# A change to a kernel

A Trainium2 kernel in raw Bass. Each change is traced through the code before it is run; then its result is given, and at the end why.

## The inputs

From the reference program:

~~~python
D_MODEL = 1024
BATCH = 1
SEQ = 1024
DEPTH = 2
DEC_BATCH = 1
DEC_SEQ = 32
PAST_LEN = 512
CHUNK = 64
CONV_W = 4
A_HEADS = 8
A_DK = 128
A_DV = 128
A_QK = A_HEADS * A_DK
A_VW = A_HEADS * A_DV
A_CONV_CH = 2 * A_QK + A_VW
B_HEADS = 16
B_HD = 64
B_W = B_HEADS * B_HD
BAND_CHUNKS = 8
BAND_ROWS = BAND_CHUNKS * CHUNK
MAX_REL = 128
C_HEADS = 8
C_DK = 128
C_DV = 256
C_QK = C_HEADS * C_DK
C_VW = C_HEADS * C_DV
GATE_RANK = 16
GATE_TAU = 16.0
GLA_BLOCK = 16
MEM_LEN = 256
M_HEADS = 4
M_HD = 128
M_W = M_HEADS * M_HD
EPS = 1e-6
L0_SPLITS = (A_CONV_CH, A_HEADS, A_HEADS, A_VW, B_W, B_W, B_W, B_W)
L1_SPLITS = (C_QK, C_QK, C_VW, GATE_RANK, C_VW)
L0_IN = sum(L0_SPLITS)
L1_IN = sum(L1_SPLITS)
kernel_name = 'hybrid_streaming_encoder_step'
~~~

The reference program's inputs, by name, type and shape:

~~~text
x_prompt: float32 [1, 1024, 1024]
x_sample: float32 [1, 32, 1024]
mem_prompt: float32 [1, 256, 1024]
state_l0_gdn_conv: float32 [1, 3, 3072]
state_l0_gdn: float32 [1, 8, 128, 128]
cache_l0_band_k: float32 [1, 512, 16, 64]
cache_l0_band_v: float32 [1, 512, 16, 64]
cache_l0_mem_k: float32 [1, 256, 4, 128]
cache_l0_mem_v: float32 [1, 256, 4, 128]
state_l1_gla: float32 [1, 8, 128, 256]
cache_l1_mem_k: float32 [1, 256, 4, 128]
cache_l1_mem_v: float32 [1, 256, 4, 128]
l0_norm_g: float32 [1024]
l0_w_in: float32 [1024, 8208]
l0_conv_w: float32 [4, 3072]
l0_a_log: float32 [8]
l0_dt_bias: float32 [8]
l0_a_onorm_g: float32 [128]
l0_b_q_g: float32 [64]
l0_b_k_g: float32 [64]
l0_b_rel_bias: float32 [16, 257]
l0_w_out: float32 [2048, 1024]
l0_mnorm_g: float32 [1024]
l0_mem_norm_g: float32 [1024]
l0_w_mkv: float32 [1024, 1024]
l0_mk_g: float32 [128]
l0_w_mq: float32 [1024, 1024]
l0_mq_g: float32 [128]
l0_w_mo: float32 [512, 1024]
l1_norm_g: float32 [1024]
l1_w_in: float32 [1024, 6160]
l1_w_gate_up: float32 [16, 1024]
l1_gate_bias: float32 [1024]
l1_c_onorm_g: float32 [256]
l1_w_out: float32 [2048, 1024]
l1_mnorm_g: float32 [1024]
l1_mem_norm_g: float32 [1024]
l1_w_mkv: float32 [1024, 1024]
l1_mk_g: float32 [128]
l1_w_mq: float32 [1024, 1024]
l1_mq_g: float32 [128]
l1_w_mo: float32 [512, 1024]
~~~

## The kernel

This version passes the check below. Parts that the changes do not touch are left out, as marked.

~~~python
import math
from contextlib import ExitStack
import concourse.bass as bass
from concourse import mybir
F32 = mybir.dt.float32
ACT = mybir.ActivationFunctionType
ALU = mybir.AluOpType
AX = mybir.AxisListType
ds = bass.ds
D = 1024
KD = D // 128
NP, NS = 1024, 32
NTOK = NP + NS
TILES = 9
PAD = TILES * 128
CHUNK = 64
# ... lines 17 to 22 left out
NEG = -1e30
# ... lines 24 to 38 left out
def load_ahead(sp, loads):
    for buf, src, loaded in loads:
        sp.dma_start(buf, src).then_inc(loaded, 16)
# ... lines 42 to 56 left out
def turn_input(nc, ident, ones, eps, x_in, xT, gain, hT, ahead):
    with ExitStack() as ctx:
        def sb(n, shape):
            return ctx.enter_context(nc.sbuf_tensor("turn_" + n, shape, F32))
# ... lines 61 to 76 left out
        with nc.Block() as block:
# ... lines 78 to 108 left out
            def _(act):
                act.dma_start(g[:, :], gain.rearrange("(k p) -> p k", p=128), allow_slow_non_contiguous=True).then_inc(g_ld, 16)
                act.preload_act_table_set("natural_log_exp_and_others")
                def turned(t):
# ... lines 113 to 115 left out
                    act.activation(xT[:, :, cols(t)], TX[:, t % 2, :, 0:rows(t)], ACT.Copy).then_inc(x_act, 1)
                act.wait_ge(consts, 1)
                for t in range(TILES):
# ... lines 119 to 125 left out
                    act.activation(rs[0:r, t:t + 1], rs[0:r, t:t + 1], ACT.Exp, scale=-0.5).then_inc(rs_ok, 1)
# ... lines 127 to 130 left out
            def _(pool):
                pool.memset(ident[:, :], 0.0).then_inc(cleared, 1)
# ... lines 133 to 157 left out
H_A = 8
GC = 384
LEVELS = 6
# ... lines 161 to 165 left out
def gdn(nc, ident, ones, eps, hT, W, w_ld, w_in, conv_w, conv_state, a_log, dt_bias, onorm_g, state_in,
        gate_rows, o_dram, conv_p, conv_s, state_p, state_s, mem, mem_layers, mem_T, xT, xT_dram, OF, S3, ahead):
    with ExitStack() as ctx:
        def sb(name, shape):
            return ctx.enter_context(nc.sbuf_tensor("gdn_" + name, shape, F32))
# ... lines 171 to 175 left out
        causal = sb("causal", [128, 128])
        level = sb("level", [128, LEVELS, 128])
# ... lines 178 to 181 left out
        U = sb("U", [128, 3, 3 + NP + 3 + CHUNK])
        zraw = sb("zraw", [128, NTOK])
        conv = sb("conv", [128, 3, NP + 3 + CHUNK])
        act3 = sb("act3", [128, 3, PAD])
        zs = xT[:, 7, 0:NTOK]
        GB = sb("GB", [128, PAD])
        EG = sb("EG", [128, PAD])
        dec = xT[:, 0, :].rearrange("p (t n) -> p t n", n=128)
# ... lines 190 to 195 stand in the diff
        KR = xT[:, 4, :].rearrange("p (t n) -> p t n", n=128)
        KE = xT[:, 5, :].rearrange("p (t n) -> p t n", n=128)
        KZ = sb("KZ", [128, 2, TILES, 128])
# ... lines 199 to 202 left out
        tap = sb("tap", [128, NP + 3 + CHUNK])
        cwv = sb("cwv", [128, 7])
        Ub = sb("Ub", [128, 2, 128])
        S, Sn = S3[:, 0:2, :], S3[:, 2, :]
# ... lines 207 to 210 left out
        gn = sb("gn", [128, TILES])
        kss, qss, kin, rk, cc, negc, epsq = (sb(n, [128, TILES]) for n in ("kss", "qss", "kin", "rk", "cc", "negc", "epsq"))
# ... lines 213 to 216 left out
        P3 = ctx.enter_context(nc.psum_tensor("gdn_P3", [128, 3, 512], F32))
        X3 = ctx.enter_context(nc.psum_tensor("gdn_X3", [128, 3, 512], F32))
# ... lines 219 to 236 left out
        p_step, tok_done, st_g, x_st, o_padded = sem("p_step"), sem("tok_done"), sem("st_g"), sem("x_st"), sem("o_padded")
# ... lines 238 to 241 left out
        gb_ld = sem("gb_ld")
# ... lines 243 to 248 left out
        next_g, diffs, dec_ok = sem("next_g"), sem("diffs"), sem("dec_ok")
        kk_done, qk_done, at_ok, qk_ok = sem("kk_done"), sem("qk_done"), sem("at_ok"), sem("qk_ok")
        masked, tt_ok, tm_ok = sem("masked"), sem("tt_ok"), sem("tm_ok")
        v_done, v_out, x_done = sem("v_done"), sem("v_out"), sem("x_done")
# ... lines 253 to 263 left out
        FILL_NEXT = {"turn": 8, "k": 4, "q": 4, "qk": 3, "v": 3, "level": 3, "chain": 2, "ws": 2, "su": 1}
        FILL_LAST = {"turn": 4, "k": 4, "q": 4, "qk": 3, "v": 3, "level": 2, "chain": 2, "ws": 2, "su": 0}
        PROJ_ENDS = [8 * (m + 1) for m in range(12)]
        MEM_ENDS = [16 * x + 12 + 4 * m for x in range(4) for m in range(2)]
        def places(fill):
            def steps_at(place, n=0):
# ... lines 270 to 274 left out
                if place == "level":
                    return at + fill["level"] * n
                at += fill["level"] * LAST + fill["chain"]
                return at + (fill["ws"] + fill["su"]) * n
# ... lines 279 to 284 stand in the diff
            return col[:, 3 * g:3 * g + 3].unsqueeze(2).broadcast_to([128, 3, 128])
        def chunk(c):
            t, a = (c // 2, c % 2)
            return t, a, slice(64 * a, 64 * a + 64), slice(64 - 64 * a, 128 - 64 * a)
# ... lines 289 to 294 stand in the diff
                def load_w(n, j, col):
# ... lines 296 to 301 stand in the diff
                    sp.dma_start(state_s[ds(h, 1), :, :].rearrange("o d v -> d (o v)"), Sn[:, :]).then_inc(st_s, 16)
                def store_tails(h):
                    sp.wait_ge(tail_out, h + 1)
                    for j in (1, 2, 0):
                        col = h * 128 + 1024 * j
                        sp.dma_start(conv_p[:, ds(col, 128)], tailsT[3 * j:3 * j + 3, :]).then_inc(st_tail, 16)
                        sp.dma_start(conv_s[:, ds(col, 128)], tailsT[9 + 3 * j:12 + 3 * j, :]).then_inc(st_tail, 16)
                def store_out(h):
                    sp.wait_ge(o_fin, h * 3 + 3)
                    sp.dma_start(o_dram[ds(h * 128, 128), 0:NP], OF[:, 0:NP]).then_inc(st_o, 16)
                    sp.dma_start(o_dram[ds(h * 128, 128), NP:NTOK], OF[:, NP:NTOK]).then_inc(st_o, 16)
# ... lines 313 to 329 left out
                sp.dma_start(alog[:, :], a_log.unsqueeze(1)).then_inc(ld_small, 16)
                sp.dma_start(dtb[:, :], dt_bias.unsqueeze(1)).then_inc(ld_small, 16)
                sp.dma_start(onorm[:, :], onorm_g.unsqueeze(1)).then_inc(ld_small, 16)
# ... lines 333 to 339 left out
                for k in range(KD):
                    sp.dma_start(xT_dram[128 * k:128 * k + 128, :], xT[:, k, 0:NTOK]).then_inc(x_st, 16)
                sp.dma_start(sall[:, :, :], state_in.rearrange("h d v -> d h v")).then_inc(ld_state, 16)
                next_w(0, 0)
                next_w(0, 1)
                sp.wait_ge(d_step, 5)
# ... lines 346 to 351 stand in the diff
                for l in range(2):
                    for m in range(2):
                        sp.dma_start(mem_T[l].rearrange("(k p) t -> p k t", p=128)[:, :, 128 * m:128 * m + 128],
# ... lines 355 to 358 left out
                with sp.Fori(1, H_A - 1) as h:
# ... lines 360 to 401 left out
            def _(pe):
# ... lines 403 to 440 left out
                def head(h, more, before):
# ... lines 442 to 454 left out
                    for g in range(3):
                        for t in range(3):
                            c = 384 * g + 128 * t
                            mm = pe.transpose(X3[:, g, 128 * t:128 * t + 128], act3[:, 1, c:c + 128], ident[:, :])
                        mm.then_inc(k_turn, 1)
                    wait(pe, o_add, h * TILES)
                    for g in range(3):
# ... lines 462 to 470 stand in the diff
                    for g in range(3):
                        pe.wait_ge(k_rows, h * 3 + g + 1)
                        for t in range(3):
                            c = 384 * g + 128 * t
                            mm = pe.transpose(X3[:, g, 128 * t:128 * t + 128], act3[:, 0, c:c + 128], ident[:, :])
                        mm.then_inc(q_turn, 1)
                    fill(FILL["qk"])
                    for g in range(3):
                        pe.wait_ge(q_sq, h * 3 + g + 1)
                        for t in range(3):
                            c = 384 * g + 128 * t
                            mm = pe.matmul(X3[:, g, 128 * t:128 * t + 128], act3[:, 1, c:c + 128], act3[:, 0, c:c + 128],
# ... lines 483 to 486 left out
                    for g in range(3):
                        pe.wait_ge(qk_ok, h * 3 + g + 1)
                        for t in range(3):
                            c = 384 * g + 128 * t
                            mm = pe.transpose(X3[:, g, 128 * t:128 * t + 128], act3[:, 2, c:c + 128], ident[:, :])
                        mm.then_inc(v_turn, 1)
                    pe.wait_ge(tails_ok, h * 2 + 2)
                    pe.transpose(X3[0:18, 2, GC:GC + 128], tails[:, :], ident[:, :]).then_inc(v_turn, 1)
                    for l in range(1, LEVELS):
                        for g in range(3):
# ... lines 497 to 504 stand in the diff
                            pe.wait_ge(v_out, h * 15 + 3 * (l - 1) + g + 1)
                            if l == 1:
                                pe.wait_ge(vb_ok, h * 3 + g + 1)
# ... lines 508 to 515 stand in the diff
                    for g in range(3):
                        pe.wait_ge(tt_ok, h * 18 + 3 * LAST + g + 1)
                        for t in range(3 * g, 3 * g + 3):
                            mm = pe.matmul(P3[:, g, 128 * (t - 3 * g):128 * (t - 3 * g) + 128], KE[:, t, :], TT[:, t, :],
                                           start=True, stop=True)
                        mm.then_inc(w_done, 1)
                        for t in range(3 * g, 3 * g + 3):
                            mm = pe.matmul(X3[:, g, 128 * (t - 3 * g):128 * (t - 3 * g) + 128], TT[:, t, :], VB[:, t, :],
# ... lines 524 to 529 left out
                    for c in range(N):
                        t, a, P, _ = chunk(c)
# ... lines 532 to 548 left out
                        pe.matmul(X3[:, 2, 0:128], KZ[:, a, t, :], Ub[:, t % 2, :], start=True, stop=True).then_inc(su_done, 1)
                        if ends_tile(c):
# ... lines 551 to 554 left out
                            pe.matmul(P3[:, t % 2, 0:128], QK[:, t, :], Ub[:, t % 2, :], start=True, stop=True).then_inc(o_done, 1)
# ... lines 556 to 591 left out
                for q, (row, p0) in enumerate(((G, 0), (beta, 32), (eg, 0), (egl, 0))):
                    for t in range(TILES):
                        c = (q * TILES + t) * H_A
                        bank = pb if p0 else px
                        mm = pe.transpose(bank[:, c:c + H_A], row[:, 128 * t:128 * t + 128], ident[p0:p0 + H_A, p0:p0 + H_A])
                mm.then_inc(tok_done, 1)
                first_tile(8)
# ... lines 599 to 605 stand in the diff
            @block.scalar
            def _(act):
                def proj_copy(n, m):
# ... lines 609 to 613 left out
                    else:
# ... lines 615 to 620 left out
                        if c0 + w > NP:
                            w = NP - c0
                            act.activation(dst[:, 0:w], pj[:, m % 2, 0:w], ACT.Copy)
                            dst = U[:, j, 6 + NP:6 + NTOK]
                            act.activation(dst, pj[:, m % 2, w:w + NS], ACT.Copy).then_inc(proj_out, 1)
                            return
                    act.activation(dst, pj[:, m % 2, 0:w], ACT.Copy).then_inc(proj_out, 1)
                def mem_copy(i):
# ... lines 629 to 632 left out
                        act.wait_ge(tails_ok, H_A * 2)
                    else:
                        act.wait_ge(mk_st[m], 16 * x)
# ... lines 636 to 642 stand in the diff
                    FILL = FILL_NEXT if more else FILL_LAST
                    steps_at = places(FILL)
                    def jobs(steps):
# ... lines 646 to 650 left out
                    def silu_of(j, sem, value):
                        act.wait_ge(sem, value)
                        act.activation(act3[:, j, 0:NP], conv[:, j, 0:NP], ACT.Silu).then_inc(silu, 1)
                        act.activation(act3[:, j, NP:CW], conv[:, j, NP + 3:], ACT.Silu).then_inc(silu, 1)
# ... lines 655 to 676 left out
                    for g in range(3):
                        act.wait_ge(q_turn, h * 3 + g + 1)
                        for t in range(3):
                            s = act.activation(VV[:, 3 * g + t, :], X3[:, g, 128 * t:128 * t + 128], ACT.Square,
                                               accum_out=qss[:, 3 * g + t:3 * g + t + 1])
                        s.then_inc(q_sq, 1)
                    act.preload_act_table_set("natural_log_exp_and_others")
                    wait(act, vb_ok, h * 3)
# ... lines 685 to 691 stand in the diff
                    for l in range(1, LEVELS):
                        for g in range(3):
# ... lines 694 to 700 stand in the diff
                        act.activation(WQ[:, 3 * g:3 * g + 3, 0:4:3, :],
                                       P3[:, g, 0:GC].rearrange("p (t s n) -> p t s n", t=3, s=2), ACT.Copy).then_inc(w_out, 1)
                    jobs(steps_at("chain", 0))
                    act.wait_ge(q_sq, h * 3 + 3)
                    for c in range(N):
                        t, a, P, X = chunk(c)
                        act.wait_ge(ws_done, h * N + c + 1)
                        act.activation(OI[P, t, :], X3[X, c % 2, 0:128], ACT.Copy).then_inc(inter_ok, 1)
                        jobs(steps_at("chain", c + 1) - FILL["su"])
                        if c % 2 == 0 and c:
                            u = t - 1
                            act.wait_ge(o_add, h * TILES + u + 1)
                            act.activation(VV[:, u, :], OI[:, u, :], ACT.Square, accum_out=oss[:, u:u + 1]).then_inc(o_sq, 1)
                        if c in (8, 14):
# ... lines 715 to 718 left out
                            act.activation(rs[:, 3 * g:3 * g + 3], rs[:, 3 * g:3 * g + 3], ACT.Exp, scale=-0.5).then_inc(o_rs, 1)
# ... lines 720 to 728 left out
                    act.activation(rs[:, 6:9], rs[:, 6:9], ACT.Exp, scale=-0.5).then_inc(o_rs, 1)
# ... lines 730 to 734 left out
                act.activation(alog[:, :], alog[:, :], ACT.Exp).then_inc(a_step, 1)
# ... lines 736 to 742 left out
                act.activation(e[:, 0:NTOK], e[:, 0:NTOK], ACT.Exp, scale=-1.0).then_inc(a_step, 1)
# ... lines 744 to 746 left out
                act.activation(b[:, 0:NTOK], ab[32:32 + H_A, 0:NTOK], ACT.Exp, scale=-1.0).then_inc(a_step, 1)
# ... lines 748 to 751 left out
                act.activation(beta[:, 0:NTOK], b[:, 0:NTOK], ACT.Exp, scale=-1.0).then_inc(a_step, 1)
                proj_copy(0, 4)
                act.wait_ge(ld_mem, 64)
                act.wait_ge(x_st, KD * 16)
# ... lines 756 to 761 left out
                act.activation(mss[:, 1, :], mss[:, 1, :], ACT.Exp, scale=-0.5).then_inc(m_rs, 1)
                proj_copy(0, 5)
                act.wait_ge(m_rs, 1)
                for m in range(2):
                    act.activation(M[m], M[m], ACT.Copy, scale=mss[:, 1, m:m + 1]).then_inc(m_scaled, 1)
                proj_copy(0, 6)
                act.wait_ge(d_step, 5)
                act.activation(eg, G, ACT.Exp).then_inc(a_step, 1)
                proj_copy(0, 7)
                act.wait_ge(d_step, 6)
                act.activation(egl, egl, ACT.Exp).then_inc(a_step, 1)
# ... lines 773 to 779 left out
                with act.Fori(1, H_A - 1) as h:
# ... lines 781 to 783 left out
            def _(dve):
                def next_gates(n):
                    wait(dve, diffs, n * TILES)
                    dve.tensor_copy(gn[:, :], tok[:, ds(n, 1), 0, :].rearrange("p o t -> p (o t)")).then_inc(next_g, 1)
# ... lines 788 to 795 stand in the diff
                    dve.wait_ge(o_turn, h * 3 + g + 1)
                    dve.wait_ge(silu_z, h + 1)
                    if g == 0:
                        wait(dve, st_o, h * 32)
                    dve.scalar_tensor_tensor(OF[:, c0:c0 + w], P3[:, 2, 0:w], onorm[:, 0:1], zs[:, c0:c0 + w],
                                             ALU.mult, ALU.mult).then_inc(o_fin, 1)
                def head(h, more, before):
                    wait(dve, params, h * 5)
                    dve.tensor_copy(cwc[:, :, :], taps[:, :, :].rearrange("p (j h) s -> p h j s", j=3)[:, ds(h, 1), :, :]
                                    .rearrange("p o j s -> p (o j) s")).then_inc(params, 1)
                    wait(dve, kz_ok, h * 6)
                    dve.tensor_copy(cur[:, :, :], tok[:, ds(h, 1), 1:3, :].rearrange("p o q t -> p (o q) t")).then_inc(params, 1)
                    for a in range(2):
                        P = slice(64 * a, 64 * a + 64)
                        dve.tensor_copy(cz[P, a, :], tok[P, ds(h, 1), 3, :].rearrange("p o t -> p (o t)")).then_inc(params, 1)
# ... lines 811 to 838 left out
                    dve.tensor_tensor(cc[:, :], cur[:, 0, :], kin[:, :], ALU.mult).then_inc(k_coef, 1)
                    dve.wait_ge(k_coef, h * 4 + 3)
                    wait(dve, masked, h * 18)
                    for g in range(3):
# ... lines 843 to 864 stand in the diff
                        dve.tensor_tensor(g3(VB, g), p3(X3, g), by_token(rk, g), ALU.mult).then_inc(vb_ok, 1)
                    wait(dve, st_tail, h * 96)
                    dve.tensor_copy(tailsT[:, :], X3[0:18, 2, GC:GC + 128]).then_inc(tail_out, 1)
# ... lines 868 to 877 stand in the diff
                    dve.wait_ge(q_eps, h * 2 + 1)
                    dve.tensor_scalar(epsq[:, :], epsq[:, :], EPS * 128.0, None, ALU.mult).then_inc(q_eps, 1)
                    for g in range(3):
                        dve.wait_ge(u0_done, h * 3 + g + 1)
                        dve.tensor_tensor(g3(CU, g), p3(X3, g), by_token(cc, g), ALU.mult).then_inc(cu_ok, 1)
# ... lines 883 to 894 left out
                    for c in range(N):
                        t, a, P, _ = chunk(c)
# ... lines 897 to 914 left out
                        if ends_tile(c):
                            dve.wait_ge(o_done, h * TILES + t + 1)
                            dve.wait_ge(inter_ok, h * N + c + 1)
                            dve.tensor_tensor(OI[:, t, :], OI[:, t, :], P3[:, t % 2, 0:128], ALU.add).then_inc(o_add, 1)
# ... lines 919 to 943 left out
                step(dve.tensor_tensor(egl[:, :].rearrange("p (c n) -> p c n", n=CHUNK), last,
                                       G[:, :].rearrange("p (c n) -> p c n", n=CHUNK), ALU.subtract))
                dve.wait_ge(x_st, KD * 16)
# ... lines 947 to 949 left out
                for m in range(2):
                    for r in range(2):
                        dve.wait_ge(m_turn, 2 * m + r + 1)
                        for l in range(2):
                            dve.tensor_tensor(mT[l][m][:, 4 * r:4 * r + 4, :], X3[:, 2 - r, :].rearrange("p (k n) -> p k n", k=4),
                                              mg[:, l, 4 * r:4 * r + 4].unsqueeze(2).broadcast_to([128, 4, 128]),
                                              ALU.mult).then_inc(m_ok, 1)
                dve.wait_ge(tok_done, 1)
                places_of = tok[:, :, :, :].rearrange("p h q t -> p q t h")
                by_place = [bank[:, 0:4 * TILES * H_A].rearrange("p (q t h) -> p q t h", q=4, t=TILES) for bank in (px, pb)]
# ... lines 960 to 966 stand in the diff
                head(0, True, False)
                with dve.Fori(1, H_A - 1) as h:
# ... lines 969 to 972 left out
            def _(pool):
# ... lines 974 to 977 left out
                pool.memset(fresh[:, :].rearrange("p (c n) -> p c n", n=CHUNK)[:, :, 0:1], 0.0).then_inc(cleared, 1)
                pool.memset(GB[:, CW:PAD], 0.0)
                pool.memset(act3[:, :, CW:PAD], 0.0)
                pool.memset(U[:, :, 0:3], 0.0)
                pool.memset(U[:, :, NP + 6 + NS:], 0.0).then_inc(padded, 1)
                pool.memset(causal[:, :], 0.0).then_inc(p_step, 1)
                pool.memset(level[:, :, :], 0.0).then_inc(p_step, 1)
                pool.wait_ge(p_step, 2)
                pool.affine_select(out=causal[:, :], in_=causal[:, :], compare_op=ALU.is_ge, fill=NEG, base=0,
                                   pattern=[[1, 128]], channel_multiplier=-1).then_inc(p_step, 1)
                for l in range(LEVELS):
# ... lines 989 to 1003 stand in the diff
                def taps_v(n):
                    wait(pool, v_taps, n * 2)
                    wait(pool, conv_v, n * 7)
                    pool.tensor_copy(cwv[:, :], taps[:, 16:24, :][:, ds(n, 1), :].rearrange("p o s -> p (o s)")).then_inc(v_taps, 1)
                    pool.wait_ge(v_taps, n * 2 + 1)
                    pool.tensor_tensor(U[:, 2, NP + 3:NP + 6], cwv[:, 4:7], ones[:, 0:3], ALU.mult).then_inc(v_taps, 1)
                def conv_values(n, steps):
                    w = NP + 3 + CHUNK
                    for i in steps:
# ... lines 1013 to 1019 left out
                        if i == 0 or i % 2:
                            dst = tap if i else conv[:, 2, :]
                            pool.tensor_tensor(dst[:, 0:w], U[:, 2, k:k + w], cwv[:, k:k + 1].broadcast_to([128, w]),
# ... lines 1023 to 1025 left out
                def head(h, more, before):
                    wait(pool, ws_done, h * N)
                    wait(pool, s_ok, h * N)
                    pool.tensor_copy(Ss[:, :], sall[:, ds(h, 1), :].rearrange("p o n -> p (o n)")).then_inc(ss_ok, 1)
                    if before:
                        scale_out(h - 1, 2)
                    pool.wait_ge(params, h * 5 + 4)
# ... lines 1033 to 1043 stand in the diff
                                pool.tensor_tensor(WQ[:, 3 * g:3 * g + 3, 1:3, :].rearrange("p t s n -> p t (s n)"),
# ... lines 1045 to 1062 stand in the diff
                    scale_out(h, 0)
                    if more:
                        conv_values(h + 1, range(3, 7))
                    scale_out(h, 1)
# ... lines 1067 to 1073 stand in the diff
                pool.wait_ge(m_st, 64)
                head(0, True, False)
                with pool.Fori(1, H_A - 1) as h:
# ... lines 1077 to 1082 left out
BAND = 9 * CHUNK
# ... lines 1084 to 1089 left out
def band(nc, ident, ones, eps, hT, W, w_ld, w_in, q_g, k_g, rel_bias, cache_k, cache_v, bias_rows,
# ... lines 1091 to 1093 left out
    with ExitStack() as ctx:
        def sb(n, shape):
            return ctx.enter_context(nc.sbuf_tensor("band_" + n, shape, F32))
# ... lines 1097 to 1130 left out
        for at, w in ((768, 384), (768 + 384 * (H_A - 1), 288)):
# ... lines 1132 to 1146 left out
        eo_ld, x_ld, x_st = [[sem("eo_ld0"), sem("eo_ld0b")], [sem("eo_ld1")], [sem("eo_ld2")]], [sem("x_ld0"), sem("x_ld1")], [sem("x_st0"), sem("x_st1")]
# ... lines 1148 to 1204 left out
        def by_halves(buf, u, at=0):
            w = halves(u)
            return buf[:, at:at + keys(u)].rearrange("p (b n) -> p b n", b=len(w))
        with nc.Block() as block:
            @block.sync
            def _(sp):
                def load_w(n, j):
                    sp.dma_start(W[:, BAND_SLOT[j], :, :], w_cols[:, :, ds(n * 128 + COL[j], 128)]).then_inc(w_ld[j], 16)
                def load_keys(n):
                    sp.dma_start(ckr[:, :, :], cache_k.rearrange("(m p) d -> p m d", p=128)[:, :, ds(n * 128, 128)]).then_inc(ck_ld, 16)
                def load_values(n, p):
                    sp.dma_start(VC[p][:, :, :], cache_v.rearrange("(m p) d -> p m d", p=128)[:, :, ds(n * 128, 128)]).then_inc(vc_ld, 16)
# ... lines 1217 to 1256 left out
                def pair(n, p, more, values):
# ... lines 1258 to 1262 left out
                    sp.dma_start(o_dram[ds(n * 128 + 1024, 128), :], OF[:, :]).then_inc(st_o, 16)
# ... lines 1264 to 1267 left out
                for x, g in enumerate((q_g, k_g)):
                    for e in range(2):
                        sp.dma_start(g2[64 * e:64 * e + 64, x:x + 1], g.unsqueeze(1)).then_inc(g_ld, 16)
# ... lines 1271 to 1295 left out
                sp.wait_ge(x_st[0], 6 * 16)
                sp.wait_ge(x_st[1], 6 * 16)
# ... lines 1298 to 1431 left out
            def _(act):
# ... lines 1433 to 1447 left out
                def take(n, p, m):
# ... lines 1449 to 1451 left out
                    if kind in FAST:
# ... lines 1453 to 1459 left out
                        act.activation(fast_place(target(p, x), UNITS_OF[u], kind), src[:, 0:fast_width(UNITS_OF[u], kind)],
                                       ACT.Copy).then_inc(act_out, 1)
# ... lines 1462 to 1479 left out
                    elif kind == "ko":
                        wait(act, st_k, n * 32)
                        act.activation(KO[0:NS, 4, :], src[0:NS, 0:128], ACT.Copy).then_inc(act_out, 1)
                    elif kind == "ck":
                        wait(act, s_done, (n - 1) * UNITS)
                        act.activation(CK[p][:, :], src, ACT.Copy).then_inc(act_out, 1)
                    else:
# ... lines 1487 to 1490 left out
                        act.activation(VT[p][:, t0:t1, :], src[:, 0:128 * (t1 - t0)].rearrange("p (t n) -> p t n", n=128),
                                       ACT.Copy).then_inc(act_out, 1)
# ... lines 1493 to 1500 left out
                def sigmoid(n, p, step):
# ... lines 1502 to 1508 left out
                    if step == 1:
                        act.activation(s, s, ACT.Exp, scale=-1.0).then_inc(z_act, 1)
                    elif step == 2:
                        act.activation(s, s, ACT.Ln, bias=1.0).then_inc(z_act, 1)
                    else:
                        act.wait_ge(z_log, n + 1)
                        act.activation(s, s, ACT.Exp).then_inc(z_act, 1)
                def pair(n, p, more):
# ... lines 1517 to 1530 left out
                    def copy_turned(u):
# ... lines 1532 to 1537 left out
                        act.activation(ET[:, u % 2, 0:w], PT[:, 0:w], ACT.Copy).then_inc(et_a, 1)
# ... lines 1539 to 1564 left out
            def _(dve):
# ... lines 1566 to 1598 left out
                def normalise(n, p, s, h):
# ... lines 1600 to 1603 left out
                    if s == 4:
                        for e in range(2):
                            P = slice(64 * e, 64 * e + 64)
# ... lines 1607 to 1612 left out
                    else:
                        for e in range(2):
                            P, c0 = slice(64 * e, 64 * e + 64), SPLIT * h + 256 * u
# ... lines 1616 to 1628 left out
                def pair(n, p, more, again=True):
# ... lines 1630 to 1666 left out
                    def gate(u):
# ... lines 1668 to 1676 left out
                        for e in range(2):
                            P = slice(64 * e, 64 * e + 64)
# ... lines 1679 to 1690 left out
                    dve.scalar_tensor_tensor(vraw[:, 0:NTOK], zs[p][:, :], 0.0, vraw[:, 0:NTOK], ALU.min, ALU.subtract).then_inc(z_log, 1)
# ... lines 1692 to 1780 left out
SPLIT = 512
# ... lines 1782 to 1798 left out
        mm = pe.matmul(bank[:, 0:w], left(name, k), right(name, k, unit[0], w),
                       start=name in ("P1", "P5", "P2") and k == 0, stop=k == FAST_K - 1, skip_group_check=True)
# ... lines 1801 to 1814 left out
        elif name in ("P6", "P3", "P7"):
# ... lines 1816 to 1879 left out
def gla(nc, ident, ones, eps, hT, W, w_ld, w_in, w_up, gate_bias, onorm_g, state_in, o_dram, state_p, state_s,
# ... lines 1881 to 1883 left out
    with ExitStack() as ctx:
        def sb(n, shape):
            return ctx.enter_context(nc.sbuf_tensor("gla_" + n, shape, F32))
# ... lines 1887 to 1890 left out
        seen = sb("seen", [128, 128])
# ... lines 1892 to 1910 left out
        AT = sb("AT", [128, TILES, 128])
        CB = AT[:, :, :].rearrange("p t n -> p (t n)")[:, 0:CW]
        KT = sb("KT", [128, TILES, 128])
        S = sb("S", [128, 2, DV_C])
# ... lines 1915 to 1925 left out
        X = ctx.enter_context(nc.psum_tensor("gla_X", [128, 3, 512], F32))
# ... lines 1927 to 1934 left out
        eo_ld, x_ld, x_st = [[sem("eo_ld0"), sem("eo_ld0b")], [sem("eo_ld1")], [sem("eo_ld2")]], [sem("x_ld0"), sem("x_ld1")], [sem("x_st0"), sem("x_st1")]
# ... lines 1936 to 1943 left out
        at_done, at_ok, kt_done, kt_ok = sem("at_done"), sem("at_ok"), sem("kt_done"), sem("kt_ok")
# ... lines 1945 to 1954 left out
        ROUNDS = [(PP, (0, 1)), (X[:, 2, :], (2, 3)), (O[:, 0, :], (4, 5)), (O[:, 1, :], (6, 7)), (PP, (8,))]
# ... lines 1956 to 1991 left out
        with nc.Block() as block:
# ... lines 1993 to 2066 left out
            def _(pe):
# ... lines 2068 to 2098 left out
                def turn_values(h, r):
                    bank, tiles = ROUNDS[r]
# ... lines 2101 to 2220 left out
            def _(act):
# ... lines 2222 to 2231 left out
                def values_out(h, r):
                    bank, tiles = ROUNDS[r]
# ... lines 2234 to 2512 left out
def early_o(sp, o_dram, o_early, o_ld, c, k0=0, k1=8):
# ... lines 2514 to 2557 left out
def finish_layer(nc, l, ident, ones, eps, hT, Wb, late_ld, rest_ld, w_out, w_mq, w_mo, mnorm_g, mq_g, o_dram,
# ... lines 2559 to 2561 left out
    with ExitStack() as ctx:
        def sb(n, shape):
            return ctx.enter_context(nc.sbuf_tensor(f"fin{l}_{n}", shape, F32))
# ... lines 2565 to 2580 left out
        ps = ctx.enter_context(nc.psum_tensor(f"fin{l}_ps", [128, 8, 512], F32))
# ... lines 2582 to 2659 left out
        with nc.Block() as block:
# ... lines 2661 to 2717 left out
            def _(pe):
# ... lines 2719 to 2748 left out
                for b, (n, r) in enumerate(BLOCKS):
# ... lines 2750 to 2760 left out
                    for u, unit_ in enumerate(UNITS_OF):
                        for name in FAST:
# ... lines 2763 to 2768 left out
                            bank = ps[:, step % 2, :]
# ... lines 2770 to 3293 left out
def hybrid_streaming_encoder_step(nc, x_prompt, x_sample, mem_prompt, state_l0_gdn_conv, state_l0_gdn,
# ... lines 3295 to 3306 left out
    gate_rows = scratch("gate_rows", [H_A, PAD])
# ... lines 3308 to 3313 left out
    with ExitStack() as ctx:
        ident = ctx.enter_context(nc.sbuf_tensor("ident", [128, 128], F32))
# ... lines 3316 to 3325 left out
        with nc.sbuf_tensor("o_last", [128, PAD], F32) as o_last, nc.sbuf_tensor("S3", [128, 3, 128], F32) as S3:
            with nc.sbuf_tensor("x_kept", [128, KD, PAD], F32) as x_kept:
# ... lines 3328 to 3365 left out
    outs = [nc.dram_tensor(f"out_{i}_dram", shape, _mybir.dt.from_np(_np.dtype("float32")), kind="ExternalOutput").ap()
            for i, shape in enumerate(_OUTS)]
# ... lines 3368 to 3370 left out
~~~

## The check

Each version is built for the chip and then run in the instruction-level simulator with its race detector on. The run must end, and the outputs must be finite and agree with the reference within bounds. A version can fail by a data race, a semaphore race, a deadlock, NaN or inf, wrong values, a read of memory that it has not written, or a refusal by the build. The simulator fills memory that was never written with NaN and refuses most reads of bytes that still belong to an earlier tile.

## Change 1, to the kernel above

~~~diff
--- before.py
+++ after.py
@@ -190,6 +190,9 @@
         AT = sb("AT", [128, TILES, 128])
         QK = sb("QK", [128, TILES, 128])
         TT = sb("TT", [128, TILES, 128])
+        TI = AT[:, :, CHUNK:128]
+        GO = dec[:, :, CHUNK:128]
+        eyes = sb("eyes", [128, CHUNK])
         TM = xT[:, 1, :].rearrange("p (t n) -> p t n", n=128)
         BT = xT[:, 2, :].rearrange("p (t n) -> p t n", n=128)
         VV = xT[:, 3, :].rearrange("p (t n) -> p t n", n=128)
@@ -279,6 +282,10 @@
             return steps_at
         def g3(buf, g):
             return buf[:, 3 * g:3 * g + 3, :]
+        def own(buf, g):
+            return buf[:, 3 * g:3 * g + 3, 0:CHUNK]
+        def p3_own(bank, g):
+            return bank[:, g, 0:3 * CHUNK].rearrange("p (t n) -> p t n", t=3)
         def p3(bank, g):
             return bank[:, g, 0:GC].rearrange("p (t n) -> p t n", t=3)
         def by_token(col, g):
@@ -289,6 +296,7 @@
         def ends_tile(c):
             return c % 2 == 1 or c == N - 1
         TURN_AT = {10: 0, 16: 1}
+        HALVES = (slice(0, CHUNK), slice(CHUNK, 2 * CHUNK))
         with nc.Block() as block:
             @block.sync
             def _(sp):
@@ -296,6 +304,9 @@
                     sp.dma_start(W[:, j, :, :], w_cols[:, :, ds(col, 128)]).then_inc(w_ld[j], 16)
                 def load_gates(n):
                     sp.dma_start(GB[:, 0:CW], gate_rows[ds(n, 1), 0:CW].to_broadcast([128, CW])).then_inc(gb_ld, 16)
+                    for a, P in enumerate(HALVES):
+                        chunks = gate_rows[ds(n, 1), :].rearrange("o (t a i) -> o t a i", a=2, i=CHUNK)[:, :, a, :]
+                        sp.dma_start(GO[P, :, :], chunks.to_broadcast([CHUNK, TILES, CHUNK])).then_inc(gb_ld, 16)
                 def store_state(h):
                     sp.wait_ge(s_ok, h * N + N)
                     sp.dma_start(state_p[ds(h, 1), :, :].rearrange("o d v -> d (o v)"), S[:, 0, :]).then_inc(st_p, 16)
@@ -346,6 +357,7 @@
                 sp.dma_start(gate_rows, G).then_inc(st_g, 16)
                 sp.wait_ge(st_g, 16)
                 sp.wait_ge(padded, 1)
+                sp.wait_ge(x_st, KD * 16)
                 load_gates(0)
                 next_w(0, 2)
                 sp.wait_ge(m_ok, 8)
@@ -462,9 +474,9 @@
                         if g == 2:
                             wait(pe, o_fin, h * 3)
                         for t in range(3):
-                            c = 384 * g + 128 * t
-                            mm = pe.matmul(P3[:, g, 128 * t:128 * t + 128], act3[:, 1, c:c + 128], act3[:, 1, c:c + 128],
-                                           start=True, stop=True)
+                            for a, P in enumerate(HALVES):
+                                k = act3[:, 1, 384 * g + 128 * t + 64 * a:384 * g + 128 * t + 64 * a + 64]
+                                mm = pe.matmul(P3[P, g, 64 * t:64 * t + 64], k, k, start=True, stop=True)
                         mm.then_inc(kk_done, 1)
                     fill(FILL["q"])
                     pe.wait_ge(silu, h * 6 + 4)
@@ -497,8 +509,9 @@
                             pe.wait_ge(masked, h * 18 + 3 * l + g + 1)
                             pe.wait_ge(tm_ok, h * 15 + 3 * (l - 1) + g + 1)
                             for t in range(3):
-                                mm = pe.matmul(P3[:, g, 128 * t:128 * t + 128], BT[:, 3 * g + t, :], TM[:, 3 * g + t, :],
-                                               start=True, stop=True)
+                                for P in HALVES:
+                                    mm = pe.matmul(P3[P, g, 64 * t:64 * t + 64], BT[P, 3 * g + t, 0:64], TM[P, 3 * g + t, 0:64],
+                                                   start=True, stop=True)
                             mm.then_inc(v_done, 1)
                         fill(1)
                         for g in range(3):
@@ -508,8 +521,9 @@
                                 if g == 2:
                                     pe.wait_ge(tail_out, h + 1)
                             for t in range(3):
-                                mm = pe.matmul(X3[:, g, 128 * t:128 * t + 128], VV[:, 3 * g + t, :], TT[:, 3 * g + t, :],
-                                               start=True, stop=True)
+                                for P in HALVES:
+                                    mm = pe.matmul(X3[P, g, 64 * t:64 * t + 64], VV[P, 3 * g + t, 0:64], TI[P, 3 * g + t, :],
+                                                   start=True, stop=True)
                             mm.then_inc(x_done, 1)
                         fill(FILL["level"] - 1)
                     pe.wait_ge(ke_ok, h * 3 + 3)
@@ -599,7 +613,7 @@
                 pe.wait_ge(padded, 1)
                 pe.wait_ge(o_padded, 1)
                 head(0, True, False)
-                with pe.Fori(1, H_A - 1) as h:
+                for h in range(1, H_A - 1):
                     head(h, True, True)
                 head(H_A - 1, False, True)
                 turn_out(H_A - 1, 2)
@@ -636,7 +650,7 @@
                     act.activation(mem_out[m], pj[:, m, :], ACT.Copy).then_inc(mk_out, 1)
                 def gates(n, g):
                     act.wait_ge(diffs, n * TILES + 3 * g + 3)
-                    act.activation(g3(dec, g), g3(dec, g), ACT.Exp).then_inc(dec_ok, 1)
+                    act.activation(own(dec, g), own(dec, g), ACT.Exp).then_inc(dec_ok, 1)
                 def head(h, more, before):
                     ends = PROJ_ENDS if more else MEM_ENDS
                     left = list(range(len(ends)))
@@ -685,7 +699,7 @@
                     act.activation(rk[:, :], kss[:, :], ACT.Ln, bias=eps[:, 0:1]).then_inc(rk_ok, 1)
                     act.wait_ge(rk_ok, h * 2 + 1)
                     act.activation(rk[:, :], rk[:, :], ACT.Exp, scale=0.5).then_inc(rk_ok, 1)
-                    act.wait_ge(gb_ld, h * 16 + 16)
+                    act.wait_ge(gb_ld, h * 48 + 48)
                     act.activation(EG[:, :], GB[:, :], ACT.Exp).then_inc(eg_ok, 1)
                     jobs(steps_at("v"))
                     act.wait_ge(q_sq, h * 3 + 3)
@@ -694,7 +708,7 @@
                             act.wait_ge(v_done, h * 15 + 3 * (l - 1) + g + 1)
                             if l > 1:
                                 act.wait_ge(x_done, h * 15 + 3 * (l - 2) + g + 1)
-                            act.activation(g3(VV, g), p3(P3, g), ACT.Copy).then_inc(v_out, 1)
+                            act.activation(own(VV, g), p3_own(P3, g), ACT.Copy).then_inc(v_out, 1)
                         jobs(steps_at("level", l))
                     for g in range(3):
                         act.wait_ge(w_done, h * 3 + g + 1)
@@ -788,8 +802,8 @@
                 def difference(n, t):
                     if t == 0:
                         dve.wait_ge(next_g, n + 1)
-                        dve.wait_ge(gb_ld, n * 16 + 16)
-                    dve.scalar_tensor_tensor(dec[:, t, :], GB[:, 128 * t:128 * t + 128], gn[:, t:t + 1], causal[:, :],
+                        dve.wait_ge(gb_ld, n * 48 + 48)
+                    dve.scalar_tensor_tensor(dec[:, t, 0:64], GO[:, t, :], gn[:, t:t + 1], causal[:, 0:64],
                                              ALU.subtract, ALU.add).then_inc(diffs, 1)
                 def finish(h, g):
                     c0, w = 384 * g, 384 if g < 2 else NTOK - 768
@@ -843,22 +857,24 @@
                         dve.wait_ge(kk_done, h * 3 + g + 1)
                         dve.wait_ge(dec_ok, h * 3 + g + 1)
                         for t in range(3 * g, 3 * g + 3):
-                            s = dve.scalar_tensor_tensor(AT[:, t, :], P3[:, g, 128 * (t - 3 * g):128 * (t - 3 * g) + 128],
-                                                         cc[:, t:t + 1], dec[:, t, :], ALU.mult, ALU.mult)
+                            s = dve.scalar_tensor_tensor(AT[:, t, 0:64], P3[:, g, 64 * (t - 3 * g):64 * (t - 3 * g) + 64],
+                                                         cc[:, t:t + 1], dec[:, t, 0:64], ALU.mult, ALU.mult)
                         s.then_inc(at_ok, 1)
                     dve.tensor_scalar(negc[:, :], cc[:, :], -1.0, None, ALU.mult).then_inc(k_coef, 1)
-                    eye = ident[:, :].unsqueeze(1).broadcast_to([128, 3, 128])
+                    eye = eyes[:, :].unsqueeze(1).broadcast_to([128, 3, 64])
                     wait(dve, u0_done, h * 3)
                     wait(dve, o_done, h * TILES)
                     for g in range(3):
                         dve.wait_ge(qk_done, h * 3 + g + 1)
-                        dve.tensor_tensor(g3(QK, g), p3(X3, g), g3(dec, g), ALU.mult).then_inc(qk_ok, 1)
+                        for P in HALVES:
+                            mm = dve.tensor_tensor(g3(QK, g)[P, :, P], p3(X3, g)[P, :, P], own(dec, g)[P, :, :], ALU.mult)
+                        mm.then_inc(qk_ok, 1)
                     for g in range(3):
                         dve.wait_ge(masked, h * 18 + g + 1)
-                        dve.tensor_tensor(g3(TT, g), eye, g3(BT, g), ALU.subtract).then_inc(tt_ok, 1)
+                        dve.tensor_tensor(g3(TI, g), eye, own(BT, g), ALU.subtract).then_inc(tt_ok, 1)
                     for g in range(3):
                         dve.wait_ge(tt_ok, h * 18 + g + 1)
-                        dve.transpose(g3(TM, g), g3(TT, g)).then_inc(tm_ok, 1)
+                        dve.transpose(own(TM, g), g3(TI, g)).then_inc(tm_ok, 1)
                     dve.wait_ge(rk_ok, h * 2 + 2)
                     for g in range(3):
                         dve.wait_ge(v_turn, h * 4 + (g + 1 if g < 2 else 4))
@@ -868,10 +884,14 @@
                     for l in range(1, LEVELS):
                         for g in range(3):
                             dve.wait_ge(x_done, h * 15 + 3 * (l - 1) + g + 1)
-                            dve.tensor_tensor(g3(TT, g), g3(TT, g), p3(X3, g), ALU.subtract).then_inc(tt_ok, 1)
                             if l < LAST:
+                                dve.tensor_tensor(g3(TI, g), g3(TI, g), p3_own(X3, g), ALU.subtract).then_inc(tt_ok, 1)
                                 dve.wait_ge(tt_ok, h * 18 + 3 * l + g + 1)
-                                dve.transpose(g3(TM, g), g3(TT, g)).then_inc(tm_ok, 1)
+                                dve.transpose(own(TM, g), g3(TI, g)).then_inc(tm_ok, 1)
+                            else:
+                                for P in HALVES:
+                                    mm = dve.tensor_tensor(g3(TT, g)[P, :, P], g3(TI, g)[P, :, :], p3_own(X3, g)[P, :, :], ALU.subtract)
+                                mm.then_inc(tt_ok, 1)
                     dve.wait_ge(q_sq, h * 3 + 3)
                     wait(dve, ms_ok, h * 3)
                     dve.tensor_scalar(epsq[:, :], qss[:, :], EPS, None, ALU.add).then_inc(q_eps, 1)
@@ -960,7 +980,9 @@
                 dve.tensor_copy(places_of[:, 0, :, :], by_place[0][:, 0, :, :])
                 dve.tensor_copy(places_of[:, 2:4, :, :], by_place[0][:, 2:4, :, :])
                 step(dve.tensor_copy(places_of[:, 1, :, :], by_place[1][:, 1, :, :]))
-                dve.wait_ge(p_step, 4 + LEVELS)
+                dve.memset(QK[:, :, :], 0.0)
+                dve.memset(TT[:, :, :], 0.0)
+                dve.wait_ge(p_step, 4 + 3 * LEVELS)
                 next_gates(0)
                 for t in range(TILES):
                     difference(0, t)
@@ -989,15 +1011,21 @@
                     v = level[:, l, :].rearrange("p (b u r) -> p b u r", u=2, r=1 << l)[:, :, 1, :]
                     pool.memset(v, 1.0).then_inc(p_step, 1)
                 pool.wait_ge(p_step, 3 + LEVELS)
-                pool.memset(causal[0:CHUNK, CHUNK:128], NEG).then_inc(p_step, 1)
                 for l in range(LEVELS):
                     s, nb = 1 << l, 64 >> l
                     v = level[:, l, :].rearrange("p (b u r) -> p b u r", u=2, r=s)[:, :, 1, :]
                     pool.affine_select(out=v, in_=v, compare_op=ALU.is_ge, fill=0.0, base=0,
                                        pattern=[[-2 * s, nb], [0, s]], channel_multiplier=1).then_inc(p_step, 1)
-                    pool.wait_ge(p_step, 5 + LEVELS + 2 * l)
+                    pool.wait_ge(p_step, 4 + LEVELS + 2 * l)
                     pool.affine_select(out=v, in_=v, compare_op=ALU.is_ge, fill=0.0, base=s - 1,
                                        pattern=[[2 * s, nb], [0, s]], channel_multiplier=-1).then_inc(p_step, 1)
+                pool.wait_ge(p_step, 3 + 3 * LEVELS)
+                pool.tensor_copy(causal[CHUNK:128, 0:CHUNK], causal[CHUNK:128, CHUNK:128]).then_inc(p_step, 1)
+                pool.wait_ge(p_step, 4 + 3 * LEVELS)
+                pool.tensor_copy(level[CHUNK:128, :, 0:CHUNK], level[CHUNK:128, :, CHUNK:128]).then_inc(p_step, 1)
+                for a, P in enumerate(HALVES):
+                    pool.wait_ge(p_step, 5 + 3 * LEVELS + a)
+                    pool.tensor_copy(eyes[P, :], ident[P, P]).then_inc(p_step, 1)
                 def scale_out(h, g):
                     pool.wait_ge(o_rs, h * 3 + g + 1)
                     pool.tensor_tensor(g3(OI, g), g3(OI, g), by_token(rs, g), ALU.mult).then_inc(o_scaled, 1)
@@ -1033,11 +1061,19 @@
                     wait(pool, w_done, h * 3)
                     wait(pool, su_done, h * N)
                     for l in range(LEVELS):
-                        if l == 0:
+                        mask = level[:, l, 0:CHUNK].unsqueeze(1).broadcast_to([128, 3, CHUNK])
+                        for g in range(3):
+                            pool.wait_ge(at_ok, h * 3 + g + 1)
+                            if l == 1:
+                                pool.wait_ge(tt_ok, h * 18 + g + 1)
+                            elif l > 1:
+                                pool.wait_ge(v_done, h * 15 + 3 * (l - 2) + g + 1)
+                            pool.tensor_tensor(own(BT, g), own(AT, g), mask, ALU.mult).then_inc(masked, 1)
+                        if l == 1:
                             for g in range(3):
                                 pool.wait_ge(k_rows, h * 3 + g + 1)
                                 pool.tensor_tensor(g3(KE, g), g3(KR, g), by_token(cur[:, 1, :], g), ALU.mult).then_inc(ke_ok, 1)
-                        elif l == 3:
+                        elif l == 2:
                             pool.wait_ge(eg_ok, h + 1)
                             pool.wait_ge(silu, h * 6 + 4)
                             for g in range(3):
@@ -1045,18 +1081,10 @@
                                                    act3[:, 0, 384 * g:384 * g + 384].rearrange("p (t n) -> p t n", t=3),
                                                    EG[:, 384 * g:384 * g + 384].rearrange("p (t n) -> p t n", t=3),
                                                    ALU.mult).then_inc(qg_ok, 1)
-                        elif l >= 4:
-                            a = l - 4
+                        elif l in (3, 4):
+                            a = l - 3
                             for g in range(3):
                                 pool.tensor_tensor(g3(KZ[:, a, :, :], g), g3(KR, g), by_token(cz[:, a, :], g), ALU.mult).then_inc(kz_ok, 1)
-                        mask = level[:, l, :].unsqueeze(1).broadcast_to([128, 3, 128])
-                        for g in range(3):
-                            pool.wait_ge(at_ok, h * 3 + g + 1)
-                            if l == 1:
-                                pool.wait_ge(tt_ok, h * 18 + g + 1)
-                            elif l > 1:
-                                pool.wait_ge(v_done, h * 15 + 3 * (l - 2) + g + 1)
-                            pool.tensor_tensor(g3(BT, g), g3(AT, g), mask, ALU.mult).then_inc(masked, 1)
                     if more:
                         taps_v(h + 1)
                         conv_values(h + 1, range(3))
@@ -1067,7 +1095,7 @@
                 pool.wait_ge(d_step, 1)
                 taps_v(0)
                 conv_values(0, range(7))
-                pool.wait_ge(p_step, 4 + 3 * LEVELS)
+                pool.wait_ge(p_step, 7 + 3 * LEVELS)
                 pool.wait_ge(ld_state, 16)
                 pool.wait_ge(tok_done, 1)
                 pool.wait_ge(st_g, 16)
~~~

### Trace

1. Hunks in order.
- New views `TI` (`AT` columns 64:128) and `GO` (`dec` columns 64:128, inside `xT[:, 0]`); new tile `eyes` [128, 64].
- Helpers `own`, `p3_own`, `HALVES`.
- `load_gates`: two more DMAs, `gate_rows` into `GO[P]`, on `gb_ld`.
- SP waits `x_st` 128 before `load_gates(0)`.
- KK matmuls become 64-wide halves into `P3[P, g, 64t:64t+64]`.
- Level matmuls into `P3` and `X3` become per-half, with operands `BT[P]`, `TM[P]`, `VV[P]`, `TI[P]`.
- PE `Fori` becomes a Python loop.
- ACT: `Exp` on `own(dec)`, `gb_ld` count 48, `VV` copy narrowed.
- DVE: `difference` reads `GO`; `AT`, `QK`, `TI`, `TM`, `TT` narrowed; memsets of `QK`, `TT`; `p_step` wait `4 + 3 * LEVELS`.
- Pool: one memset removed, four copies added, `p_step` counts changed; the mask loop moves ahead of the `KE`, `WQ`, `KZ` work; final wait `7 + 3 * LEVELS`.

2. `p_step`, LEVELS = 6. Two memsets give 2, the causal select 3, six level memsets 9. Old code: the `NEG` memset made 10, twelve selects ended at 22 = `4 + 3 * LEVELS`, the old final Pool wait. New code: level l's first select brings the count to 10 + 2l, and the wait is `4 + LEVELS + 2 * l` = 10 + 2l, for l = 0 value 10, l = 5 value 20. The selects end at 21 = `3 + 3 * LEVELS`. The causal copy gives 22, the level copy 23, the `eyes` copies 24 and 25 = `7 + 3 * LEVELS`. Every wait is reachable. DVE's wait for 22 follows the causal copy, since Pool itself waits for 21 before issuing it.

3. Is `eyes` written before DVE reads it? DVE waits only for `p_step` 22. The read `tensor_tensor(g3(TI, g), eye, ...)` stands behind `dve.wait_ge(masked, h * 18 + g + 1)`. Pool raises `masked` inside `head`, after `pool.wait_ge(p_step, 7 + 3 * LEVELS)`. That chain orders both halves of `eyes` first.

4. `gb_ld`. Three DMAs at 16 give 48 per head: waits 48, 96, up to 384 for head 7. Both consumers wait for the full sum `n * 48 + 48`. The guard on later `load_gates` calls is left out. `GO` for head 0 overwrites `xT[:, 0]`, which the `xT_dram` store reads; `sp.wait_ge(x_st, KD * 16)` closes that. `gate_rows` is [8, PAD] = 9 × 2 × 64 columns, so the rearrange fits. It is written whole by `sp.dma_start(gate_rows, G)`; the shape of `G` is not printed, though `row[:, 128 * t:128 * t + 128]` for t up to 8 implies PAD columns. The write is complete at `st_g` 16.

5. KK matmuls. `k` is `act3[:, 1, ...64 columns]` on all 128 partitions, so both halves are in one row tile. Outputs go to partitions 0:64 and 64:128 of bank g, which are different column tiles. The Trainium skill, "PSUM — Partial Sum Buffer", allows different column tiles to share a bank on disjoint partitions. Each matmul has `start=True, stop=True`, so cleared bits harm nothing.

6. Level matmuls, head 0, l = 1, g = 0. The loop `for t in range(3): for P in HALVES:` issues, with no wait between them:
- t0, P = 0:64: operands `BT[0:64, 0, 0:64]`, `TM[0:64, 0, 0:64]`; output `P3[0:64, 0, 0:64]`.
- t0, P = 64:128: operands start at partition 64; output `P3[64:128, 0, 0:64]`.
- t1, P = 0:64: operands at partition 0; output `P3[0:64, 0, 64:128]`.
- and so on to t2, P = 64:128.
The Trainium skill, "TensorE: Matmul & The Clock Gate", says the row position comes from the operands' SBUF start partition and that matmuls in different row groups run concurrently. So the tiles alternate between (0, 0) and (64, 64). `P3` is [128, 3, 512] fp32, so `P3[:, g]` is one 2 KiB bank, and both row tiles write it.

7. Do the two row tiles conflict in that bank? The same PSUM page quotes the vendor guide: different row tiles cannot access one bank at the same time, and software must synchronise them. That quoted rule has no exception for disjoint partitions. The measured error on that page concerns one bank and one quadrant. Here row tile 0 writes quadrants 0 and 1, and row tile 64 writes quadrants 2 and 3. So the measured case is not met, and the vendor's rule by bank is. No line places a semaphore between the halves; the only increment is `mm.then_inc(v_done, 1)` on the sixth matmul. In-order completion orders the ends, and it does not keep the writes from overlapping in time. The `X3` loop with `VV[P]`, `TI[P]` has the same shape. The suspicion stays open as a bank conflict, first at head 0, l = 1, g = 0.

8. `TI` against `AT`. Columns 64:128 and 0:64 are disjoint, so Pool's reads of `own(AT)` at every level do not meet DVE's writes of `TI`. PE reads `TI` in the `X3` matmuls behind `tm_ok`, which follows `tt_ok` for l < LAST. DVE rewrites `TI` after `x_done` of that level. At l = LAST, `TT[P, :, P]` reads `TI`, written at l − 1; DVE waited for that `tt_ok` before its transpose. `tt_ok` remains 18 per head and `tm_ok` 15.

9. Memsets of `QK` and `TT` carry no increment. The next DVE writes to them come in `head(0)`, after DVE's waits on its own later instructions, for example `dve.wait_ge(k_coef, h * 4 + 3)`. DVE's queue is strict FIFO, so those waits cover the memsets. PE reads the zero blocks behind `qk_ok` and `tt_ok`. Whether unprinted prologue code uses `QK` or `TT` as staging is not shown.

10. Two-half DVE writes with the increment on the second. In the `QK` case the inputs are one PSUM and one SBUF operand, all starting at P. Starts 0 and 64 are quadrant-aligned. The `TT` case is the same. The increment on the last instruction of a FIFO queue covers the pair.

11. Pool reorder. `KE` at l == 1 now follows the mask writes. `masked` stays 18 per head. `KE` waits `k_rows`, `WQ` waits `eg_ok` and `silu`. ACT raises `eg_ok` before its level loop, after `gb_ld`, so no cycle with `v_done` forms. `KZ` at l = 3, 4 gives 6 `kz_ok`. All waits moved with their blocks. Level-2 masks wait `v_done` of level 1, which needs only `masked` of level 1.

12. Values. For a partition in half a, `GO` holds that half's chunk gates. `causal[64:128, 0:64]` copies the lower diagonal block. The level masks are copied likewise, and their period 2s ≤ 64 divides 64. `eyes` is the stacked identity. The 32×32 DVE transpose acts on the same diagonal blocks. The numbers appear consistent. Growth in SBUF is 256 bytes per partition.

13. Weighing. Counts, initialisation and values close on printed lines. The open item is step 7: unsynchronised matmuls from row tiles 0 and 64 into one bank of `P3`, then `X3`, present on every schedule. The disjoint quadrants leave real room for the detector to accept them. The stated rule for row tiles is by bank, so the forecast is a PSUM bank conflict in the first level matmuls of head 0.

Verdict before the run: it fails with a data race (chance of passing: 40 in 100).

### Result

The version failed with a data race.

~~~text
RaceCondition: Serialization hazard (Pool instruction with Q7 core 0 reading SBUF partitions 64-79 then Pool instruction with Q7 core 4 reading SBUF partitions 64-79): the earlier instruction is Pool instruction #40 and engine Pool is only synchronized with Pool instructions through #39 when the current instruction issues; two Q7 cores both reading, or both writing, the same 16 SBUF partitions at the same time can corrupt data and hang the Pool engine (seen on trn2 hardware). Make the Pool engine wait for the earlier instruction's completion before it issues the current one.
Earlier instruction:
I-7701 :  PL TensorCopy wait:S[gdn_p_step]>=24 out=[dt.float32@gdn_eyes_set+4096:[[64, 64], [1, 64]]] in=[dt.float32@ident_set+8256:[[128, 64], [1, 64]]]  update:S[gdn_p_step]++1
Current instruction:
I-7703 :  PL TensorCopy wait:S[gdn_d_step]>=1 out=[dt.float32@gdn_cwv_set:[[7, 128], [1, 7]]] in=[dt.float32@gdn_taps_set+112:[[168, 128], [1, 7]]]  update:S[gdn_v_taps]++1
~~~

## Trying a fix

The earlier line, I-7701, is the added `pool.tensor_copy(eyes[P, :], ident[P, P])` for the upper half: waiting for 24, it reads `ident` from partition 64, so Q7 core 0 serves 64-79. The current line, I-7703, is the `cwv` copy in `taps_v(0)`: it reads 128 partitions of `taps` from partition 0, so core 4 serves 64-79. Its `d_step` wait says nothing of Pool. The last Pool wait passed, 24, covers instructions through #39; the upper copy, #40, raises `p_step` to 25. The wait for 25, `7 + 3 * LEVELS`, stands only after `taps_v(0)` and `conv_values(0, range(7))`. It has to come before both. The other added copies that change the start partition already wait for their predecessors, at 21, 22, 23 and 24.

~~~diff
--- before.py
+++ after.py
@@ -1093,8 +1093,8 @@
                         conv_values(h + 1, range(3, 7))
                     scale_out(h, 1)
+                pool.wait_ge(p_step, 7 + 3 * LEVELS)
                 pool.wait_ge(d_step, 1)
                 taps_v(0)
                 conv_values(0, range(7))
-                pool.wait_ge(p_step, 7 + 3 * LEVELS)
                 pool.wait_ge(ld_state, 16)
                 pool.wait_ge(tok_done, 1)
~~~

The moved wait makes #40 complete before any 128-partition Pool instruction follows. Its value, 25, is reached by Pool's own earlier instructions, so no cycle forms, and `masked` still comes after both halves of `eyes`. No count or space total changes. The remaining risk is a fault the run had not reached: the matmuls of two row tiles in one bank of `P3` or `X3`, although they write different quadrants, or a left-out guard on `GO`. Chance of passing: 77 in 100.

The patched version passed the check.

The run confirms that the early wait for 25 ends the reported hazard and that the new order builds and finishes with agreeing values; the patched version was not run on a chip. It cures the fault: Pool now waits for the last `eyes` copy before `taps_v(0)`. It gives up only the overlap of that copy with the Pool instructions after it. The change stays whole. One sentence before the run miscounts: besides the upper `eyes` copy there are three added copies, which wait for 21, 22 and 23. The wait for 24 is the upper copy's own, and the `level` copy keeps the start partition, 64, of the `causal` copy before it.

## Why change 1 failed

In a Pool instruction the Q7 cores are counted from the operand's start partition, so two instructions that start at different partitions can put two cores on the same 16 partitions, even in different tensors. The Trainium skill, "GPSIMD Engine Reference", says consecutive Pool instructions are no barrier between cores.

Before the change the late wait was harmless: the last `affine_select` took all 128 partitions of `level`, so each core kept its own. The message reports corruption and hangs on trn2; the chip was not run.

The trace in hindsight. The verdict was right, but by a wrong cause. Steps 7 and 13 decided it: "a PSUM bank conflict in the first level matmuls of head 0". The reported fault comes before `head(0, True, False)`, and the patched version keeps those half matmuls, so the check accepts them; the chip was not run. Step 11 is false in "needs only `masked` of level 1": PE also waits on `tm_ok`. Step 2's counts hold (21 to 25), but steps 2 and 3 never noted that `taps_v(0)` issues before the wait for 25. Steps 4 and 9 rested on left-out lines (later `load_gates` guards, the shape of `G`, staging in `QK` or `TT`), so step 13 claims too much in "close on printed lines"; the run of the patched version raises nothing there.

To carry over. When a change adds a Pool compute instruction, compare the start partitions of its operands with those of the Pool instructions around it, even on unrelated tensors. Where two Q7 cores would both read, or both write, the same 16 partitions, check that a wait that covers the earlier instruction's completion, or an explicit drain, stands between the two rather than later in the stream.
